# A change to a kernel

A Trainium2 kernel in Tile. Each change is traced through the code before it is run; then its result is given, and at the end why.

## The inputs

From the reference program:

~~~python
D_MODEL = 2048
BATCH = 1
SEQ = 256
DEPTH = 2
LRU_WIDTH = D_MODEL // 2
LRU_HEADS = 4
LRU_BLOCK = LRU_WIDTH // LRU_HEADS
CONV_WIDTH = 4
LRU_C = 8.0
HGRN_WIDTH = D_MODEL // 2
HGRN_EXPAND = 128
HGRN_HEADS = HGRN_WIDTH // HGRN_EXPAND
HGRN_HEAD_V = HGRN_WIDTH // HGRN_HEADS
HGRN_CHUNK = 64
ATTN_HEADS = 16
HEAD_DIM = D_MODEL // ATTN_HEADS
ROPE_DIM = HEAD_DIM // 4
ROPE_THETA = 500000.0
DILATED_GROUPS = ((128, 1), (512, 4), (2048, 16))
DSWA_BLOCK = 128
D_FF = 4 * D_MODEL
NORM_EPS = 1e-6
N_EVEN = (DEPTH + 1) // 2
N_ODD = DEPTH // 2
IN_SPLITS = (LRU_WIDTH, 2 * LRU_WIDTH, 2 * LRU_WIDTH + HGRN_WIDTH,
             2 * LRU_WIDTH + 2 * HGRN_WIDTH, 2 * LRU_WIDTH + 3 * HGRN_WIDTH)
IN_COLS = 2 * LRU_WIDTH + 4 * HGRN_WIDTH
kernel_name = 'hybrid_rglru_hgrn2_dilated_swa'
F32 = jnp.float32
~~~

The reference program's inputs, by name, type and shape:

~~~text
x: float32 [1, 256, 2048]
positions: int32 [1, 256]
norm_mix: float32 [2, 2048]
norm_mlp: float32 [2, 2048]
final_norm: float32 [2048]
rec_w_in: float32 [1, 2048, 6144]
rec_conv_w: float32 [1, 4, 1024]
rec_conv_b: float32 [1, 1024]
lru_w_a: float32 [1, 4, 256, 256]
lru_b_a: float32 [1, 1024]
lru_w_i: float32 [1, 4, 256, 256]
lru_b_i: float32 [1, 1024]
lru_lambda: float32 [1, 1024]
hgrn_lb_logits: float32 [3, 1024]
hgrn_g_norm: float32 [1, 1024]
rec_w_out: float32 [1, 2048, 2048]
attn_w_qkv: float32 [1, 2048, 6144]
attn_w_o: float32 [1, 2048, 2048]
mlp_w1: float32 [2, 2048, 8192]
mlp_w2: float32 [2, 8192, 2048]
~~~

## The kernel

This version passes the check below. Parts that the changes do not touch are left out, as marked.

~~~python
import math
from contextlib import ExitStack
import numpy as np
import concourse.bass as bass
import concourse.tile as tile
from concourse import mybir
from concourse._compat import with_exitstack
F32 = mybir.dt.float32
F32R = mybir.dt.float32r
BF16 = mybir.dt.bfloat16
I32 = mybir.dt.int32
I8 = mybir.dt.int8
AF = mybir.ActivationFunctionType
OP = mybir.AluOpType
AX = mybir.AxisListType
PSUM = bass.MemoryType.PSUM
P = 128
S = 256
D = 2048
KB = D // P
EPS = 1e-6
LEVELS = (1, 2, 4, 8, 16, 32, 64)
NLEV = len(LEVELS)
COLS = {}
# ... lines 25 to 30 left out
NCOL = _at
TC_ID, TC_LNC, TC_FREQ = 0, 128, 512
NTAB = 528
@with_exitstack
def trunk_kernel(ctx, tc, head, x, xtok, xback, cols, tab, masks, pos, fin, w_in, w_gate, w_out, w_qkv, w_o, w1, w2, out):
    nc = tc.nc
    pool = lambda name, bufs=1, **kw: ctx.enter_context(tc.tile_pool(name=name, bufs=bufs, **kw))
    cst = pool("cst")
    act = pool("act")
    wraw = pool("wraw", 3)
# ... lines 41 to 46 left out
    stream = lambda: tc.high_priority(offset=PRIO)
    urgent = lambda: tc.high_priority(offset=URGENT)
    class InOrder:
        on = False
        def __init__(self, engine):
            self.engine, self.last = engine, []
        def __getattr__(self, name):
            call = getattr(self.engine, name)
            def issue(*args, **kw):
                i = call(*args, **kw)
                if InOrder.on:
                    self.last = [after(i, self.last)]
                return i
            setattr(self, name, issue)
            return issue
    V, A, T = InOrder(nc.vector), InOrder(nc.scalar), nc.tensor
    xall = act.tile([P, KB * S], F32, name="xall")
    xres = xall.rearrange("p (j d) -> p j d", j=2)
    bufa = act.tile([P, KB, 2 * S], F32R, name="bufa")
    class Chunks:
        def __init__(self):
            self.tiles = [act.tile([P, 4, 2 * S], F32R, name=f"bufb{n}") for n in range(4)]
        def __getitem__(self, at):
            k = at[1]
            if isinstance(k, slice):
                n = k.start // 4
                k = slice(k.start - 4 * n, k.stop - 4 * n)
            else:
                n, k = divmod(k, 4)
            return self.tiles[n][(at[0], k) + tuple(at[2:])]
    bufb = Chunks()
    openers = ExitStack()
    opening = openers.enter_context(tc.tile_pool(name="opening", bufs=1))
    both_in = opening.tile([P, 8, S + 512], F32, name="both_in")
    x_in = opening.tile([P, 8, S], F32, name="x_in")
    units = []
    made = {}
    loads, casts = [], []
    def plan(src, n):
        units.extend((src, i) for i in range(n))
    order_of = lambda src, i: ORDERS[0 if src is w1 and i not in (0, 64, ) else 2 if src is w2 and i == 120 else 1]
    def plan2(src, i):
        for what, u in order_of(src, i):
            units.append((src, None if u is None else i + u, what, i))
# ... lines 91 to 107 left out
    at = [0, 0]
    class Weights:
        def __init__(self, raw, step=2048):
            self.raw = raw
            self.hi = whi.tile([P, 2048], F32R, name="hi")
            self.lo = wlo.tile([P, 2048], F32R, name="lo")
            for at in range(0, 2048, step) if step else ():
                self.split(at, step)
        def split(self, at, n, w=None):
            h, l = self.part(at, n)
            if w is None:
                w = self.raw[:, at:at + n]
            else:
                h, l = (t.rearrange("p (k c) -> p k c", c=512) for t in (h, l))
            casts[:] = [after(A.copy(h, w), [])]
            def low():
                i = V.tensor_tensor(l, w, h.bitcast(F32), OP.subtract)
                self.ins = getattr(i, "ins", i)
            if InOrder.on and ticks:
                lows.append(low)
            else:
                low()
        def part(self, at, n):
            return self.hi[:, at:at + n], self.lo[:, at:at + n]
    def fetch():
# ... lines 133 to 137 left out
        with stream():
# ... lines 139 to 141 left out
            r = wraw.tile([P, 2048], F32, name="raw")
            loads[:] = [after(nc.sync.dma_start(r, src[i]), [])]
            made[u] = Weights(r, 2048 if src is w_in else 1024)
    held, waiting, read = {}, [], []
    def combine(u, src, i, what, i0):
        def load(name, j, home=wraw):
            held[name] = home.tile([P, 2048], F32, name="raw" if home is wraw else name)
            nc.sync.dma_start(held[name], src[j])
        def add(to, x, y):
            return V.tensor_tensor(held[to], held[x], held[y], OP.add)
        if what == "a":
            load("t1", i0 + 4, both)
            load("a", i)
            held["s"] = both.tile([P, 2048], F32, name="s")
            i = add("s", "a", "t1")
            if src is w_qkv and i0 == 8:
                after(i, [made[u - 1].ins.name])
        elif what in ("n", "d"):
            load(what, i)
        def make(step=2048):
            made[u] = Weights(held[{"t1": "s", "t2": "s", "t3": "t1", "t4": "s"}.get(what, what)], step)
        ahead = units[u + 1][2:3] if u + 1 < len(units) else ()
        if ahead == ("t2",):
            load("c", i0 + 5)
            nc.gpsimd.dma_start(held["t1"], src[i0 + 5], accum_op=OP.add)
            if (src is w2 and i0 == LATE_SUM) or (src is w1 and i0 == 64):
                make()
                after(add("s", "s", "c"), [made[u].ins.name])
                return
            add("s", "s", "c")
        make(2048 if what != "t2" else 0)
        if what == "t2":
            waiting.append(made[u])
        if what == "c":
            nc.gpsimd.dma_start(held["s"], src[i0 + 1], accum_op=OP.add)
    def fetch_first():
        for u in range(4):
            at[0] += 1
            if u < 2:
                made[u] = Weights(None, 0)
                m = u + 1
                for k in range(4 * u, 4 * u + 4, m):
                    nc.sync.dma_start(both_in[:, k:k + m], head[:, k:k + m])
                    for i in range(k, k + m):
                        args = (bufa[:, i], both_in[:, i, :S], col("nmix0", i))
                        if i:
                            split_to(*args)
                        else:
                            V.tensor_scalar(bufa[:, 0, :S], both_in[:, 0, :S], col("nmix0", 0), None, op0=OP.mult)
                        made[u].split((i - 4 * u) * 512, 512, both_in[:, i:i + 1, S:])
                        if not i:
                            low_to(*args)
                continue
            r = wraw.tile([P, 2048], F32, name="raw")
            src, i = units[u]
            made[u] = Weights(r, 0)
            nc.sync.dma_start(x_in[:, 4 * u - 8:4 * u - 4], x[:, 4 * u - 8:4 * u - 4])
            n = 1024 if u == 2 else 2048
            for m in range(0, 2048, n):
                nc.sync.dma_start(r[:, m:m + n], src[i][:, m:m + n])
            for m in range(2):
                for k in range(4 * u + 2 * m, 4 * u + 2 * m + 2):
                    split_to(bufa[:, k], x_in[:, k - 8], col("nmix0", k))
                made[u].split(1024 * m, 1024)
    ticks, lanes, lows = [], {}, []
    def settle():
        with stream():
            while lows:
                lows.pop(0)()
    def unit(src, i):
        settle()
        u = at[1]
        assert units[u][0] is src and units[u][1] in (None, i), (u, i)
        at[1] += 1
        if u + 2 >= at[0]:
            fetch()
        return made.pop(u)
    chain = []
    def mm(*args, **kw):
        chain[:] = [after(T.matmul(*args, **kw), chain)]
    def turn(out_, in_):
        chain[:] = [after(T.transpose(out_, in_, ident), chain)]
    later, turns, steps = [], [], []
    def flush(due=None):
        todo = later[:due]
        del later[:due]
        for f in todo:
            f()
    def turn_some(age=2):
        for t in turns:
            t[0] += 1
        for _ in range(2):
            if turns and turns[0][0] >= age:
                turns.pop(0)[1]()
    def after(ins, names):
        ins = getattr(ins, "ins", ins)
        for n in names:
            tc.add_manual_dep(ins, n, NOSYNC, reason="order on one engine")
        return ins.name
    tables = {AF.Exp: 0, AF.Tanh: 0, AF.Sigmoid: 1, AF.Sqrt: 2, AF.Sin: 3}
    luts = {"kind": None, "now": [], "before": []}
    spare = cst.tile([P, 1], F32, name="spare")
    def lut(out_, in_, func, **kw):
        i = A.activation(out_, in_, func, **kw)
        if luts["kind"] != tables[func]:
            luts.update(kind=tables[func], before=luts["now"], now=[])
        luts["now"].append(after(i, luts["now"][:1] or luts["before"]))
    def direct(p, w, jobs):
        for blk, mov, first, last in jobs:
            h, l = w.part(blk * P, P)
            mm(p, h, mov[:, :S], start=first, stop=False)
            mm(p, h, mov[:, S:], start=False, stop=False)
            mm(p, l, mov[:, :S], start=False, stop=last)
    def split_to(dst, src, gain=None):
        if gain is None:
            h, l = dst[..., :S], dst[..., S:]
            A.copy(h, src)
            V.tensor_tensor(l, src, h.bitcast(F32), OP.subtract)
        else:
            high_to(dst, src, gain)
            low_to(dst, src, gain)
    def high_to(dst, src, gain):
        A.activation(dst[:, :S], src, AF.Copy, scale=gain)
    def low_to(dst, src, gain):
        V.scalar_tensor_tensor(dst[:, S:], src, gain, dst[:, :S].bitcast(F32), op0=OP.mult, op1=OP.subtract)
    c_ = cst.tile([P, NCOL + 34], F32, name="c_")[:, :NCOL]
    col = lambda n, i=0, w=1: c_[:, COLS[n][0] + i:COLS[n][0] + i + w]
    ones = tmp.tile([P, ONES], F32, name="nr", bufs=1)[:, :P]
    V.memset(ones, 1.0)
    lut(spare, ones[:, :1], AF.Exp)
    warm = psc.tile([P, P], F32, name="po", bufs=1)
# ... lines 273 to 277 left out
    opened = [made[3].ins.name]
    tab_ = cst.tile([P, NTAB], F32, name="tab_")
    msk = cst.tile([P, NLEV + 2, P], I8, name="msk")
    ident = tab_[:, TC_ID:TC_ID + P]
    lnc = tab_[:, TC_LNC:TC_LNC + 384]
    epsc = cst.tile([P, 1], F32, name="epsc")
    V.memset(epsc, EPS)
    class Norm:
        def __init__(self, next=True):
            self.next = next
            self.ss = tmp.tile([P, 2, 4], F32, name="ss", bufs=2)
        def add(self, j, n, at=0, m=512, to=None):
            q = tmp.tile([P, S], F32, name="z").bitcast(BF16)
            A.activation(q[:, :m], xres[:, j, n * 512 + at:n * 512 + at + m], AF.Square,
                         accum_out=self.ss[:, j, n:n + 1] if to is None else to)
        def mean(self):
            m = tmp.tile([P, 2], F32, name="nm2", bufs=2)
            V.tensor_reduce(m, self.ss, AX.X, OP.add)
            V.tensor_scalar(m, m, 1.0 / D, EPS, op0=OP.mult, op1=OP.add)
            return m
        def inv_mean(self):
            m = self.mean()
            V.reciprocal(m, m)
            return m
    def rstd(nrm):
        r = tmp.tile([P, 2], F32, name="nr2", bufs=2)
        rsqrt(r, nrm.mean(), 2)
        return r
    def rsqrt(r, v, n):
        t = tmp.tile([P, n], F32, name=f"rs{n}", bufs=2)
        V.tensor_scalar(t.bitcast(I32), v.bitcast(I32), 1, None, op0=OP.logical_shift_right)
        V.tensor_scalar(r.bitcast(I32), t.bitcast(I32), -1.0, float(0x5F3759DF), op0=OP.mult, op1=OP.add)
        for _ in range(3):
            V.tensor_tensor(t, r, r, OP.mult)
            V.scalar_tensor_tensor(t, t, -0.5, v, op0=OP.mult, op1=OP.mult)
            V.scalar_tensor_tensor(r, t, 1.5, r, op0=OP.add, op1=OP.mult)
    def tokens(src, i0, mov, kgs=(0, 1, 2, 3), by_k=False, behind=(), then=()):
        ks = PAIRED if src is w_o else range(KB)
        ps = [pmm.tile([P, 512], F32, name="p") for _ in range(2)]
# ... lines 317 to 352 left out
    def tick(which):
        for name in which.strip("."):
            if name not in "ab":
                settle()
            with urgent():
                while lanes[name] and next(lanes[name][0], True):
                    lanes[name].pop(0)
        settle()
    def tokens_group(step, rt=None, by_k=False, behind=()):
        ticks[:] = TICKS.get(step, "").split()
        ps = tokens(w_in, 4 * PLACE[step], bufa, by_k=by_k)
        v = vgs.tile([P, 2, 512], F32, name="tk", bufs=7)
        with urgent():
            for j in range(2):
                after(A.activation(v[:, j], ps[j], AF.Copy, scale=1.0 if rt is None else rt[:, j:j + 1]), behind)
        return v
    openers.close()
    vgs = mixers.enter_context(tc.tile_pool(name="vgs", bufs=1))
    wk = mixers.enter_context(tc.tile_pool(name="wk", bufs=2))
    fetch()
    halfs = [after(nc.sync.dma_start(xres[:, 0], xtok[:, 0]), loads)]
    m = tmp.tile([P, 2], F32, name="nm2", bufs=2)
    squares = act.tile([P, 8, S], F32, name="bufb3")
    def square(j):
        q = squares[:, 4 * j:4 * j + 4].rearrange("p m s -> p (m s)").bitcast(BF16)
        return after(A.activation(q, xres[:, j], AF.Square, accum_out=m[:, j:j + 1]), casts[-1:] if j else [])
# ... lines 379 to 385 left out
    rt = tmp.tile([P, 2], F32, name="nr2", bufs=2)
# ... lines 387 to 389 left out
    sp = cst.tile([P, 8], F32, name="sp")
    lam = col("lam", 0, 8)
    e1 = cst.tile([P, 8], F32, name="e1")
    e2 = cst.tile([P, 8], F32, name="e2")
    e3 = cst.tile([P, 8], F32, name="e3")
    after(V.scalar_tensor_tensor(e1, lam, -1.0, lam, op0=OP.mult, op1=OP.min), opened)
    lut(e1, e1, AF.Exp)
    V.tensor_scalar(e2, e1, 2.0, None, op0=OP.add)
# ... lines 398 to 406 left out
    V.scalar_tensor_tensor(sp, e3, 2.0, sp, op0=OP.mult, op1=OP.add)
    sp8 = cst.tile([P, 8], F32, name="sp8")
    V.tensor_scalar(sp8, sp, -8.0, None, op0=OP.mult)
    sp4 = cst.tile([P, 8], F32, name="sp4")
    V.tensor_scalar(sp4, sp, -4.0, None, op0=OP.mult)
    lb = cst.tile([P, 8], F32, name="lb")
    omlb = cst.tile([P, 8], F32, name="omlb")
    ex = cst.tile([P, 24], F32, name="ex")
# ... lines 415 to 426 left out
    def rotary():
        room = wk.tile([P, 128], F32, name="room", bufs=1)
# ... lines 429 to 431 left out
        cosT, sinT = (cst.tile([P, 2, 32], F32, name=name) for name in ("cosT", "sinT"))
# ... lines 433 to 436 left out
        MAGIC = 12582912.0
        V.tensor_scalar(cos, ang, 1.0 / (2.0 * math.pi), None, op0=OP.mult)
        V.tensor_scalar(cos, cos, MAGIC, None, op0=OP.add)
        V.tensor_scalar(cos, cos, MAGIC, None, op0=OP.subtract)
# ... lines 441 to 445 left out
        PI = float(np.nextafter(np.float32(math.pi), np.float32(0)))
# ... lines 447 to 459 left out
    def turned(name, tiles, at, back=False):
        p = psc.tile([P, 2, S], F32, name=name, bufs=2 if name == "pl" else 1)
        for i, (z, m) in enumerate(zip(tiles, at)):
            for j in range(2):
                to = p[:, i, j * P:j * P + P]
                turn(to[:, ::-1] if back and j else to, z[:, j, m * P:m * P + P])
        return p
    def hgrn(c2):
        g, at = c2 // 2, 2 * (c2 % 2)
        bank = "pt" if at else "pd"
        heads = (2 * c2, 2 * c2 + 1)
        slot = 2048 * (c2 % 2)
# ... lines 472 to 489 left out
        kc = wk.tile([P, 2, P], F32, name="kc", bufs=2)
        def gather(c):
            pairs_ = lambda t: t.rearrange("p h (n two c) -> p h n two c", two=2, c=c)
            for j in range(2):
                A.copy(pairs_(kc)[:, :, :, j], pairs_(keys[j])[:, :, :, j])
        yield
        st = wk.tile([P, 2, 3, P], F32, name="st", bufs=2)
# ... lines 497 to 504 left out
        near = wk.tile([P, 2, 2, P], F32R, name="near", bufs=2)
# ... lines 506 to 510 left out
        while True:
            yield
            if c == 1:
                pd = psc.tile([P, 2, 2, P], F32, name=bank, bufs=1)
            pl = psc.tile([P, 2, P], F32, name="pl", bufs=2)
# ... lines 516 to 547 left out
        po = psc.tile([P, 2, 2, P], F32, name=bank, bufs=1)
# ... lines 549 to 553 left out
        if not at:
            roots[g] = wk.tile([P, 8], F32, name="hs", bufs=2)
        o = wk.tile([P, 2, 2, P], F32, name="ho", bufs=4)
# ... lines 557 to 563 left out
    def finish(g, half):
        if not half:
            hs = roots[g]
            V.tensor_scalar(hs, hs, 1.0 / P, EPS, op0=OP.mult, op1=OP.add)
            roots[g] = wk.tile([P, 8], F32, name="hr", bufs=2)
# ... lines 569 to 571 left out
        for at in pair_:
            o, z = outs[4 * g + at], done[f"g{g}"][:, :, at * P:at * P + P]
            s = tmp.tile([P, S], F32, name="z").rearrange("p (j c) -> p j c", j=2)
# ... lines 575 to 581 left out
        if g and not half:
            bufb.tiles[3] = act.tile([P, 4, 2 * S], F32R, name="bufb3")
# ... lines 584 to 587 left out
    xc = wk.tile([P, 8, S], F32, name="xc", bufs=1)
    ones_r = wk.tile([P, P], F32R, name="ones_r", bufs=1)
    A.activation(ones_r, ident, AF.Identity, scale=0.0, bias=1.0)
    def lru_in(n, half):
        b0 = 4 * n + 2 * half
        p = turned("po", [done[f"x{n}"]] * 2, (2 * half, 2 * half + 1), back=True)
        for i in range(2):
            b = b0 + i
            A.activation(xc[:, b], p[:, i], AF.Identity, bias=col("conv_b", b), scale=col("conv_w", 24 + b))
            for t in range(3):
                V.scalar_tensor_tensor(xc[:, b, 3 - t:], p[:, i, :S - 3 + t], col("conv_w", 8 * t + b),
                                       xc[:, b, 3 - t:], op0=OP.mult, op1=OP.add)
            yield
        split_to(bufb[:, b0:b0 + 2], xc[:, b0:b0 + 2])
        yield
    def lru_gates(gp):
        w = unit(w_gate, gp)
        room = rooms[gp] = act.tile([P, 8, S], F32, name="bufb3")
        for m in range(4):
            b = 4 * gp + m
            p = psc.tile([P, 512], F32, name="pl", bufs=2) if m % 2 else pmm.tile([P, 512], F32, name="p")
            for gate in range(2):
                direct(p[:, gate * S:gate * S + S], w,
                       [(gate * 8 + 2 * m + k, bufb[:, (b // 2) * 2 + k], k == 0, k == 1) for k in range(2)])
            with urgent():
                for gate, bname in enumerate(("b_a", "b_i")):
                    lut(room[:, 4 * gate + m], p[:, gate * S:gate * S + S], AF.Sigmoid, bias=col(bname, b))
# ... lines 615 to 635 left out
    def lru_gelu(n):
        y = done[f"y{n}"]
        q = outs[f"y{n}"] = vgs.tile([P, 2, 512], F32, name="tk", bufs=7)
        for j in range(2):
            A.activation(q[:, j], y[:, j], AF.Square, scale=math.sqrt(0.044715))
            V.scalar_tensor_tensor(q[:, j], q[:, j], 1.0, y[:, j], op0=OP.add, op1=OP.mult)
            lut(q[:, j], q[:, j], AF.Sigmoid, scale=2.0 * math.sqrt(2.0 / math.pi))
            V.tensor_tensor(y[:, j], y[:, j], q[:, j], OP.mult)
            yield
    def lru_out(n, half):
        b0 = 4 * n + 2 * half
        p = turned("pt" if half else "pd", [done[f"y{n}"]] * 2, (2 * half, 2 * half + 1), back=True)
        z = outs[f"y{n}"][:, half].rearrange("p (i s) -> p i s", i=2)
        V.tensor_tensor(z, p, xc[:, b0:b0 + 2], OP.mult)
        split_to(bufb[:, b0:b0 + 2], z)
        yield
    def reload():
        for j in range(2):
            nc.sync.dma_start(xres[:, j], xtok[:, j])
# ... lines 655 to 659 left out
    InOrder.on = True
# ... lines 661 to 667 left out
    both = formx = pair = formh = None
    pairs = ExitStack()
    def open_pairs(layer):
        pool_ = pairs.enter_context(tc.tile_pool(name=f"pair{layer}", bufs=1))
        return pool_, pool_.tile([P, 4, 2, 512], F32R, name="formh")
    def close_mixers():
        nonlocal both, formx, pair, formh
        mixers.close()
        both = ctx.enter_context(tc.tile_pool(name="both", bufs=1))
        formx = both.tile([P, 4, 2, 512], F32R, name="formx")
        pair, formh = open_pairs(0)
# ... lines 679 to 681 left out
    def part_forms(f, k, m, at, src):
        hi, lo = (f[:, k:k + m, h].rearrange("p m (f c) -> p m f c", f=4)[:, :, at] for h in range(2))
        A.copy(hi, src)
        V.tensor_tensor(lo, src, hi.bitcast(F32), OP.subtract)
    def combos(s1, s2, s3, s4, a11, a21, a12, a22):
        V.tensor_tensor(s1, a21, a22, OP.subtract)
        V.tensor_tensor(s3, a11, a21, OP.subtract)
        V.tensor_tensor(s2, s1, a11, OP.subtract)
        V.tensor_tensor(s4, a12, s2, OP.add)
    def add_res(ps, n, nrm, scale=None):
        at = slice(n * 512, n * 512 + 512)
        with urgent():
            for j in range(2):
                V.scalar_tensor_tensor(xres[:, j, at], ps[j], 1.0 if scale is None else scale[:, j:j + 1],
                                       xres[:, j, at], op0=OP.mult, op1=OP.add)
                if nrm:
                    nrm.add(j, n)
    def to_features(n, gname, forms=None):
        def work(half):
            k = 4 * n + 2 * half
            with urgent():
                p = psc.tile([P, 2, S], F32, name="pl", bufs=2)
# ... lines 704 to 710 left out
                z = pair.tile([P, 2, 2, P], F32, name="y4" if half else "y21")
# ... lines 712 to 718 left out
    def mixed_forms(m):
        z = pair.tile([P, 2, 2, P], F32, name="y1", bufs=2)
        b = bufb[:, 2 * m:2 * m + 2].bitcast(F32)
        V.tensor_tensor(z.rearrange("p i j c -> p i (j c)"), b[..., :S], b[..., S:], OP.add)
        a11, a21, a12, a22 = (z[:, i, j] for i in range(2) for j in range(2))
        combos(a22, a11, a21, a12, a11, a21, a12, a22)
        part_forms(formh, m, 1, slice(0, 4), z.rearrange("p i j (one c) -> p one (i j) c", one=1))
    def out_project(src, gname, kgs, behind=()):
        nrm = Norm()
        whole = any(src is w for w in (w_out, w_o, ))
        for n in range(2 if whole else 4):
            then = () if not whole else ((((), (), (0,), (1,)), ((2,), (3,), (), ())) if src is w_out else
                                         (((), (), (), (0, 1)), ((), (2,), (3,), ())))[n]
            add_res(tokens(src, 4 * n, bufb, kgs, src is w_o and not n, () if n else behind, then), n, nrm)
            to_features(n, gname, formx if n < 2 else None)
        if whole:
            second(0, 2, nrm, 1.0, -1.0, lambda n: to_features(n, gname, None), None, src)
        return nrm
    def blocks(src, i0, n0, mov, forms, events, final):
        plain = lambda j, k: (mov[:, k, j * P:j * P + P], mov[:, k, S + j * P:S + j * P + P])
        form = lambda f, k: (forms[:, k, 0, f * P:f * P + P], forms[:, k, 1, f * P:f * P + P])
        side = {"a": lambda i: plain(0, 2 * i), "d": lambda i: plain(0, 2 * i + 1), "t4": lambda i: plain(1, 2 * i + 1),
                "t1": lambda i: form(3, i), "t2": lambda i: form(0, i), "t3": lambda i: form(1, i),
                "c": lambda i: form(2, i)}
        alpha, delta, gamma = (pmm.tile([P, 512], F32, name="p") for _ in range(3))
        beta = psc.tile([P, 512], F32, name=("pd" if i0 % 16 else "pt") if src is w_qkv else "po" if n0 else "pd", bufs=1)
        bank = {"a": beta, "t1": alpha, "t2": beta, "c": alpha, "t3": beta, "d": gamma, "t4": beta}
        sums = {(0, 0): gamma, (0, 1): beta, (1, 0): alpha, (1, 1): delta}
        opened = []
        def times(bank, w, get, at=0, m=512, out_=None):
            out_ = bank if out_ is None else out_
            parts = [(i, k, 0) for i in range(4) for k in range(2)] + [(i, 0, 1) for i in range(4)]
            for n, (i, k, low) in enumerate(parts):
                mm(out_, get(i)[k], w.part(i * 512 + at, m)[low], start=not any(b is bank for b in opened),
                   stop=n == 11, skip_group_check=True)
                opened.append(bank)
        plains, did = [0, 0], []
        for what, u in order_of(src, i0 + 4 * n0):
            w = unit(src, None if u is None else i0 + 4 * n0 + u)
            due = len(later)
            did.append(what)
            if what == "t4" and plains[0] == 2:
                times(beta, w, side[what], 0, S, beta[:, :S])
                final(0, 1, beta)
                rest = psc.tile([P, 512], F32, name="pt", bufs=1)
                times(rest, w, side[what], S, S, rest[:, :S])
                events["rest"](rest[:, :S])
            elif what != "n":
                times(bank[what], w, side[what])
                if what in events:
                    events[what](bank[what])
                if what == "t1" and waiting:
                    with stream():
                        w = waiting.pop()
                        w.split(0, 2048)
                        tc.add_manual_dep(w.ins, read[-1], NOSYNC, reason="order on one engine")
            else:
                n, g = divmod(u, 4)
                plains[n] += 1
                for j in (1, 0) if n else (0, 1):
                    times(sums[n, j], w, lambda i, j=j, g=g: plain(j, 4 * g + i))
                    if plains[n] == 2 and (n, j, "t4" in did) != (0, 1, False):
                        final(n, j, sums[n, j])
                flush(due)
            turn_some()
            for f in steps.pop(0) if steps else ():
                f()
    def to_h(n, tiles):
        def work():
            ps = []
            for y in tiles:
                ps.append(psc.tile([P, 4, P], F32, name="pl", bufs=2))
                for i in range(4):
                    turn(ps[-1][:, i], y[:, i * P:i * P + P])
            with urgent():
                for j, p in enumerate(ps):
                    h = bufb[:, 4 * n:4 * n + 4, j * P:j * P + P]
                    A.copy(h, p)
                    V.tensor_tensor(bufb[:, 4 * n:4 * n + 4, S + j * P:S + j * P + P], p, h.bitcast(F32), OP.subtract)
                if n < 2:
                    z = tiles[1].rearrange("p (k c) -> p k c", k=4)
                    A.copy(z, ps[1])
                    t = tiles[0].rearrange("p (k c) -> p k c", k=4)
                    (s2, s4), (a21, a22), (a11, a12) = (
                        [v.rearrange("p (m two) c -> p two m c", two=2)[:, e] for e in range(2)] for v in (t, z, ps[0]))
                    combos(a22, s2, a21, s4, a11, a21, a12, a22)
                    for v, at in ((z, slice(1, 4, 2)), (t, slice(0, 4, 2))):
                        part_forms(formh, 2 * n, 2, at, v.rearrange("p (m two) c -> p m two c", two=2))
        later.append(work)
    def first(i0, n0):
        keep, tiles = {}, {}
        def hold(name, copy, bufs=1):
            def event(bank):
                with urgent():
                    keep[name] = pair.tile([P, 512], F32, name=name, bufs=bufs)
                    i = copy(keep[name], bank)
                    if copy == V.tensor_copy:
                        read[:] = [after(i, [])]
            return event
        def relu2(n, j, y, src):
            A.activation(y, src, AF.Relu)
            A.activation(y, y, AF.Square)
            tiles[n, j] = y
            if (n, 1 - j) in tiles:
                to_h(n0 + n, (tiles[n, 0], tiles[n, 1]))
        def u3(bank):
            with urgent():
                y = keep["y4"]
                V.tensor_tensor(y, y, bank, OP.subtract)
                V.tensor_tensor(y, keep["delta"], y, OP.add)
                relu2(1, 1, y, y)
        def final(n, j, bank):
            with urgent():
                if (n, j) == (1, 1):
                    keep["delta"] = bank
                elif (n, j) == (0, 1):
                    y = pair.tile([P, 512], F32, name="y21")
                    relu2(0, 1, y, bank)
                else:
                    y = keep["y2" if n else "y1"]
                    V.tensor_tensor(y, bank, y, OP.subtract if n else OP.add)
                    relu2(n, j, y, y)
        blocks(w1, i0, n0, bufa, formx, {"a": hold("y1", A.copy, 2), "t1": hold("y4", V.tensor_copy), "t2": hold("y2", A.copy),
                                             "t3": u3}, final)
    def second(i0, n0, nrm, r2, r2n, done, gains, src=w2):
        def to_x(bank, j, n, r, last):
            at = slice(n * 512, n * 512 + 512)
            with urgent():
                r = r if isinstance(r, float) else r[:, j:j + 1]
                read[:] = [after(V.scalar_tensor_tensor(xres[:, j, at], bank, r, xres[:, j, at],
                                                        op0=OP.mult, op1=OP.add), [])]
                if nrm and last:
                    nrm.add(j, n, 0, S if ending and (j, n) == (1, LAST) else 512)
        ending = nrm and not nrm.next
        ends = {}
        def rest(bank):
            x_ = xres[:, 1, LAST * 512 + S:LAST * 512 + 512]
            with urgent():
                V.scalar_tensor_tensor(x_, bank, r2[:, 1:2], x_, op0=OP.mult, op1=OP.add)
                nrm.add(1, LAST, S, S, nrm.rest)
        if ending and n0:
            nrm.rest = tmp.tile([P, 2], F32, name="r2n", bufs=2)[:, :1]
            ends["rest"] = rest
        def u2(bank):
            to_x(bank, 0, n0 + 1, r2n, False)
            if gains:
                gains()
        def u3(bank):
            to_x(bank, 1, n0 + 1, r2n, True)
            done(n0 + 1)
        blocks(src, i0, n0, bufb, formh,
               {"a": lambda b: to_x(b, 0, n0, r2, False), "t1": lambda b: to_x(b, 1, n0 + 1, r2, False),
                "t2": u2, "t3": u3, **ends},
               lambda n, j, b: to_x(b, j, n0 + n, r2, (n, j) != (1, 1)))
        done(n0)
    def mlp(layer, nrm, nxt, gname):
        fing = []
        def gains():
            for n, name in enumerate(("y1", "y1", "y2", "y4")):
                fing.append(pair.tile([P, 512], F32, name=name, bufs=2 if n < 2 else 1))
                nc.gpsimd.dma_start(fing[n], bass.AP(tensor=fin.tensor, offset=fin.offset + 512 * n,
                                                     ap=[[0, P], [1, 512]]))
        r2 = nrm.inv_mean()
        r2n = tmp.tile([P, 2], F32, name="r2n", bufs=2)
        V.tensor_scalar(r2n, r2, -1.0, None, op0=OP.mult)
        if not gname:
            lut(spare, epsc, AF.Sqrt)
        for q in range(4):
            ends = nxt if q == 3 else None
            def done(n):
                if ends is None:
                    return
                if gname:
                    to_features(n, gname, formx if n < 2 else None)
                elif n != LAST:
                    def gain(n=n, at=slice(n * 512, n * 512 + 512)):
                        for j in range(2):
                            V.tensor_tensor(xres[:, j, at], xres[:, j, at], fing[n], OP.mult)
                    if n < 2:
                        turns.append([-3, gain])
                    else:
                        with urgent():
                            gain()
            for n in (0, 2):
                first(layer * 64 + q * 16, n)
            for n in (0, 2):
                second(layer * 64 + q * 16, n, ends, r2, r2n, done, gains if ends and not gname and not n else None)
        return fing
    nrm = out_project(w_out, "nmlp0", (2, 3, 0, 1))
# ... lines 908 to 910 left out
    vgs = mixers.enter_context(tc.tile_pool(name="vgs1", bufs=1))
    wk = mixers.enter_context(tc.tile_pool(name="wk2", bufs=2))
    def rope(t):
        t = t.rearrange("p j (h d) -> p j h d", d=P)
        a = tmp.tile([P, S], F32, name="z").rearrange("p (j h d) -> p j h d", j=2, h=4)
        cos, sin = (angles[name][:, :, None, :] for name in ("cos", "sin"))
        for half in range(2):
            at, other = (slice(16 * h, 16 * h + 16) for h in (half, 1 - half))
            V.tensor_tensor(a[..., at], t[..., other], sin[..., at].to_broadcast([P, 2, 4, 16]), OP.mult)
        t = t[..., :32]
        V.tensor_tensor(t, t, cos.to_broadcast([P, 2, 4, 32]), OP.mult)
        V.tensor_tensor(t, t, a, OP.add)
    def columns(i0, name, bufs, turned=False):
        v = vgs.tile([P, 2, 2, 512], F32, name=name, bufs=bufs)
        early = i0 == 0
        def hold(n, j, vector=False, scale=not early):
            def event(bank):
                with urgent():
                    if not vector:
                        if scale:
                            A.activation(v[:, j, n], bank, AF.Copy, scale=rt[:, j:j + 1])
                        else:
                            A.copy(v[:, j, n], bank)
                        return
                    i = (V.tensor_scalar(v[:, j, n], bank, rt[:, j:j + 1], None, op0=OP.mult) if scale else
                         V.tensor_copy(v[:, j, n], bank))
                    read[:] = [after(i, [])]
            return event
        def add(n, j, bank, op, scale=True):
            with urgent():
                if early:
                    args = (v[:, j, n], bank) if op == OP.subtract and n and j else (bank, v[:, j, n])
                    i = V.tensor_tensor(v[:, j, n], *args, op)
                    if scale:
                        A.activation(v[:, j, n], v[:, j, n], AF.Copy, scale=rt[:, j:j + 1])
                else:
                    r, op = (rtn, OP.add) if op == OP.subtract and n and j else (rt, op)
                    i = V.scalar_tensor_tensor(v[:, j, n], bank, r[:, j:j + 1], v[:, j, n], op0=OP.mult, op1=op)
                lastv[:] = [after(i, [])]
        def final(n, j, bank):
            if (n, j) == (0, 1):
                hold(0, 1, False, True)(bank)
            elif (n, j) == (1, 0):
                add(n, j, bank, OP.subtract)
            else:
                add(n, j, bank, OP.add, not n)
        def u3(bank):
            add(1, 1, bank, OP.subtract)
        blocks(w_qkv, i0, 0, bufa, formx, {"a": hold(0, 0), "t1": hold(1, 1, True), "t2": hold(1, 0), "t3": u3}, final)
        if turned:
            with urgent():
                for n in range(2):
                    rope(v[:, :, n])
            return v
        return v.rearrange("p j n c -> p j (n c)")
    def attend(hd, z):
        qk = room[:, hd % 3]
        q, k = qk[:, :S], qk[:, S:]
        at = slice((hd % 4) * P, (hd % 4) * P + P)
        def turned():
            with urgent():
                p = psc.tile([P, 512], F32, name="pl", bufs=2)
                for n in range(2):
                    for j in range(2):
                        turn(p[:, n * S + j * P:n * S + j * P + P], z[:, j, n, at])
                A.copy(qk, p)
        def scores():
            with urgent():
                ps_ = psc.tile([P, 384], F32, name="pl", bufs=2)
                mm(ps_[:, :P], q[:, :P], k[:, :P], start=True, stop=True)
                mm(ps_[:, P:], q[:, P:], k, start=True, stop=True)
                s = wk.tile([P, 384], F32, name="as", bufs=2)
                V.scalar_tensor_tensor(s, ps_, P ** -0.5, lnc, op0=OP.mult, op1=OP.add)
                nm = wk.tile([P, 2], F32, name="nm", bufs=2)
                ll = wk.tile([P, 2], F32, name="ll", bufs=2)
# ... lines 986 to 993 left out
        def weights():
            s = made_s.pop(hd)
            with urgent():
                pt = psc.tile([P, 384], F32, name="pl", bufs=2)
# ... lines 998 to 1001 left out
                else:
                    if hd % 4 == 0:
                        held_t[hd // 4] = vgs.tile([P, 4, 512], F32, name="qk", bufs=2)
# ... lines 1005 to 1007 left out
        def mixed(name="po", bufs=1):
            vg, st = vgroups[hd // 8], made_t.pop(hd)
            if hd == 12:
                bufb.tiles[3] = act.tile([P, 4, 2 * S], F32R, name="bufb3")
            vs = slice((hd % 8) * P, (hd % 8) * P + P)
            with urgent():
                po = psc.tile([P, S], F32, name=name, bufs=bufs)
                mm(po, vg[:, 0, vs], st[:, :S], start=True, stop=False, skip_group_check=True)
                mm(po[:, P:], vg[:, 1, vs], st[:, S:], start=False, stop=True, skip_group_check=True)
                split_to(bufb[:, hd], po)
        return turned, scores, weights, mixed
    made_s, made_t, held_t = {}, {}, {}
    room = act.tile([P, 4, 512], F32, name="bufb3")
    with urgent():
        rt = rstd(nx1)
        rtn = tmp.tile([P, 2], F32, name="r2n", bufs=2)
# ... lines 1024 to 1039 left out
    def handover():
        nonlocal pair, formh
        mixers.close()
        pair, formh = open_pairs(1)
# ... lines 1044 to 1051 left out
    early = slice(LAST * 512, LAST * 512 + S)
    with urgent():
        for j in range(2):
            m = tmp.tile([P, 1], F32, name="fm", bufs=2)
            r = tmp.tile([P, 1], F32, name="fr", bufs=2)
            t = tmp.tile([P, 1], F32, name="ft", bufs=2)
# ... lines 1058 to 1067 left out
            h = tmp.tile([P, 2], F32, name="nr2", bufs=2)[:, :1]
# ... lines 1069 to 1074 left out
        for j in range(2):
            def scale(e, n, at=0, w=512, gain=False):
                x_ = xres[:, j, n * 512 + at:n * 512 + at + w]
                if gain:
                    V.scalar_tensor_tensor(x_, x_, rr[j], fing[n][:, at:at + w], op0=OP.mult, op1=OP.mult)
                elif e is A:
                    A.activation(x_, x_, AF.Copy, scale=rr[j])
                else:
                    V.tensor_scalar(x_, x_, rr[j], None, op0=OP.mult)
            def store(e, n, blocks):
                at = slice(n * 512, (n + blocks) * 512)
                e.dma_start(out[:, j, at], xres[:, j, at])
# ... lines 1087 to 1104 left out
LAST = 2
LATE_SUM = 56
PRIO = 150
URGENT = 400
ORDER = "v0 x0 x1 q0 G0 f0 q1 f1 G1 v1 g0 y0 g1 y1"
TICKS = {
# ... lines 1111 to 1118 left out
    "g1": "ab d abc . abd c . d",
    "y1": "d c dd c . d . .",
    "o0": "c . . c c . . .",
}
PLACE = {step: n for n, step in enumerate(step for step in ORDER.split() if step[0] != "G")}
WARM = 10
ONES = 240
PLACES = ((2, 3, 5, 6), (2, 5, 8, 9), (3, 7, 10, 11), (4, 9, 12, 13))
LINE = 64
SCRATCH = 4096
_A = (("a", 0), ("t1", 4))
_B = (("t2", 5), ("c", None))
_C = (("t3", None), ("d", 1), ("n", 2), ("t4", None), ("n", 3))
ORDERS = (_A + (("n", 6),) + _B + (("n", 7),) + _C, _A + (("n", 7),) + _B + (("n", 6),) + _C,
          _A + (("n", 7),) + _B + (("n", 6), ("t3", None), ("d", 1), ("n", 2), ("n", 3), ("t4", None)))
NOSYNC = mybir.DependencyInfo(mybir.DependencyClass.NoSync, mybir.DependencyReason.DATA)
def _tables():
    ident = np.eye(P, dtype=np.float32)
    q = np.arange(S)[:, None]
    k = np.arange(S)[None, :]
    d = q - k
    c = ((d >= 0) & (d <= 128)).astype(np.int32) + ((d >= 0) & (d % 4 == 0)) + ((d >= 0) & (d % 16 == 0))
    lnc = np.where(c > 0, np.log(np.maximum(c, 1)), -1e30).astype(np.float32)
    half = 16
    e = np.arange(half, dtype=np.float32) * np.float32(2.0 / 32)
    freq = (np.float32(1.0) / np.power(np.float32(500000.0), e, dtype=np.float32)).astype(np.float32)
    tab = np.zeros((P, NTAB), np.float32)
    tab[:, :P] = ident
    tab[:, TC_LNC:TC_LNC + P] = lnc[:P, :P]
    tab[:, TC_LNC + P:TC_LNC + 384] = lnc[P:]
    tab[:, TC_FREQ:] = freq
    masks = np.zeros((P, NLEV, P), np.int8)
    s = np.arange(P)[:, None]
    for lv, c_ in enumerate(LEVELS):
        col = np.arange(64)[None, :]
        for j in range(2):
            masks[:, lv, 64 * j:64 * j + 64] = (s // (2 * c_) == col // c_) & (s // c_ % 2 == j)
    return tab, masks
PAIRED = (0, 2, 4, 6, 1, 3, 5, 7) + tuple(range(8, KB))
def _layout(a):
    n = np.asarray
    blk = lambda w, nb=P: n(w).reshape(w.shape[0] // P, P, w.shape[1] // nb, nb)
    def toks(w, order=range(KB)):
        b = n(w).reshape(KB, P, -1)[list(order)].reshape(4, 4, P, w.shape[1] // 512, 512)
        return b.transpose(3, 0, 2, 1, 4).reshape(-1, P, 2048)
# ... lines 1164 to 1170 left out
    def gate(w):
        return n(w).reshape(2, 2, 2, P, 2, P).transpose(0, 3, 1, 4, 2, 5).reshape(2, P, 8, P)
# ... lines 1173 to 1175 left out
    w_qkv = [v_[:8]]
# ... lines 1177 to 1179 left out
    w1 = np.concatenate([toks(n(w)[:, q * 2048:q * 2048 + 2048], PAIRED) for w in a["mlp_w1"] for q in range(4)])
# ... lines 1181 to 1199 left out
def kernel(**inputs):
# ... lines 1201 to 1204 left out
    arrays, args = {}, []
    for name, a in _layout(inputs).items():
        arrays[f"in_{name}"] = a
        args.append(nc.dram_tensor(f"in_{name}", a.shape, mybir.dt.from_np(a.dtype), kind="ExternalInput").ap())
    args.append(nc.dram_tensor("out_0", (P, 2, D), F32, kind="ExternalOutput").ap())
# ... lines 1210 to 1215 left out
~~~

## The check

Each version is built for the chip and then run in the instruction-level simulator with its race detector on. The run must end, and the outputs must be finite and agree with the reference within bounds. A version can fail by a data race, a semaphore race, a deadlock, NaN or inf, wrong values, a read of memory that it has not written, or a refusal by the build. The simulator fills memory that was never written with NaN and refuses most reads of bytes that still belong to an earlier tile. Tile gives a tile its slot at its first write; tiles of one tag take their slots in the order in which the code first writes them, while other ready work may be reordered; a deadlock over slots is found when the kernel is built.

## Change 1, to the kernel above

~~~diff
--- before.py
+++ after.py
@@ -142,7 +142,7 @@
             r = wraw.tile([P, 2048], F32, name="raw")
             loads[:] = [after(nc.sync.dma_start(r, src[i]), [])]
             made[u] = Weights(r, 2048 if src is w_in else 1024)
-    held, waiting, read = {}, [], []
+    held, waiting = {}, []
     def combine(u, src, i, what, i0):
         def load(name, j, home=wraw):
             held[name] = home.tile([P, 2048], F32, name="raw" if home is wraw else name)
@@ -752,6 +752,10 @@
                 mm(out_, get(i)[k], w.part(i * 512 + at, m)[low], start=not any(b is bank for b in opened),
                    stop=n == 11, skip_group_check=True)
                 opened.append(bank)
+        def seed(to, bank):
+            with urgent():
+                A.copy(to, bank)
+            opened.append(to)
         plains, did = [0, 0], []
         for what, u in order_of(src, i0 + 4 * n0):
             w = unit(src, None if u is None else i0 + 4 * n0 + u)
@@ -765,17 +769,19 @@
                 events["rest"](rest[:, :S])
             elif what != "n":
                 times(bank[what], w, side[what])
-                if what in events:
+                if what == "a":
+                    seed(gamma, beta)
+                elif what == "t1":
+                    seed(delta, alpha)
+                elif what in events:
                     events[what](bank[what])
                 if what == "t1" and waiting:
                     with stream():
-                        w = waiting.pop()
-                        w.split(0, 2048)
-                        tc.add_manual_dep(w.ins, read[-1], NOSYNC, reason="order on one engine")
+                        waiting.pop().split(0, 2048)
             else:
                 n, g = divmod(u, 4)
                 plains[n] += 1
-                for j in (1, 0) if n else (0, 1):
+                for j in range(2):
                     times(sums[n, j], w, lambda i, j=j, g=g: plain(j, 4 * g + i))
                     if plains[n] == 2 and (n, j, "t4" in did) != (0, 1, False):
                         final(n, j, sums[n, j])
@@ -807,14 +813,10 @@
         later.append(work)
     def first(i0, n0):
         keep, tiles = {}, {}
-        def hold(name, copy, bufs=1):
-            def event(bank):
-                with urgent():
-                    keep[name] = pair.tile([P, 512], F32, name=name, bufs=bufs)
-                    i = copy(keep[name], bank)
-                    if copy == V.tensor_copy:
-                        read[:] = [after(i, [])]
-            return event
+        def u2(bank):
+            with urgent():
+                keep["y2"] = pair.tile([P, 512], F32, name="y2")
+                A.copy(keep["y2"], bank)
         def relu2(n, j, y, src):
             A.activation(y, src, AF.Relu)
             A.activation(y, y, AF.Square)
@@ -825,28 +827,26 @@
             with urgent():
                 y = keep["y4"]
                 V.tensor_tensor(y, y, bank, OP.subtract)
-                V.tensor_tensor(y, keep["delta"], y, OP.add)
                 relu2(1, 1, y, y)
         def final(n, j, bank):
             with urgent():
                 if (n, j) == (1, 1):
-                    keep["delta"] = bank
-                elif (n, j) == (0, 1):
-                    y = pair.tile([P, 512], F32, name="y21")
-                    relu2(0, 1, y, bank)
+                    keep["y4"] = pair.tile([P, 512], F32, name="y4")
+                    A.copy(keep["y4"], bank)
+                elif not n:
+                    y = pair.tile([P, 512], F32, name="y21" if j else "y1", bufs=1 if j else 2)
+                    relu2(0, j, y, bank)
                 else:
-                    y = keep["y2" if n else "y1"]
-                    V.tensor_tensor(y, bank, y, OP.subtract if n else OP.add)
+                    y = keep["y2"]
+                    V.tensor_tensor(y, bank, y, OP.subtract)
                     relu2(n, j, y, y)
-        blocks(w1, i0, n0, bufa, formx, {"a": hold("y1", A.copy, 2), "t1": hold("y4", V.tensor_copy), "t2": hold("y2", A.copy),
-                                             "t3": u3}, final)
+        blocks(w1, i0, n0, bufa, formx, {"t2": u2, "t3": u3}, final)
     def second(i0, n0, nrm, r2, r2n, done, gains, src=w2):
         def to_x(bank, j, n, r, last):
             at = slice(n * 512, n * 512 + 512)
             with urgent():
                 r = r if isinstance(r, float) else r[:, j:j + 1]
-                read[:] = [after(V.scalar_tensor_tensor(xres[:, j, at], bank, r, xres[:, j, at],
-                                                        op0=OP.mult, op1=OP.add), [])]
+                V.scalar_tensor_tensor(xres[:, j, at], bank, r, xres[:, j, at], op0=OP.mult, op1=OP.add)
                 if nrm and last:
                     nrm.add(j, n, 0, S if ending and (j, n) == (1, LAST) else 512)
         ending = nrm and not nrm.next
@@ -867,8 +867,7 @@
             to_x(bank, 1, n0 + 1, r2n, True)
             done(n0 + 1)
         blocks(src, i0, n0, bufb, formh,
-               {"a": lambda b: to_x(b, 0, n0, r2, False), "t1": lambda b: to_x(b, 1, n0 + 1, r2, False),
-                "t2": u2, "t3": u3, **ends},
+               {"t2": u2, "t3": u3, **ends},
                lambda n, j, b: to_x(b, j, n0 + n, r2, (n, j) != (1, 1)))
         done(n0)
     def mlp(layer, nrm, nxt, gname):
@@ -923,40 +922,28 @@
     def columns(i0, name, bufs, turned=False):
         v = vgs.tile([P, 2, 2, 512], F32, name=name, bufs=bufs)
         early = i0 == 0
-        def hold(n, j, vector=False, scale=not early):
-            def event(bank):
-                with urgent():
-                    if not vector:
-                        if scale:
-                            A.activation(v[:, j, n], bank, AF.Copy, scale=rt[:, j:j + 1])
-                        else:
-                            A.copy(v[:, j, n], bank)
-                        return
-                    i = (V.tensor_scalar(v[:, j, n], bank, rt[:, j:j + 1], None, op0=OP.mult) if scale else
-                         V.tensor_copy(v[:, j, n], bank))
-                    read[:] = [after(i, [])]
-            return event
-        def add(n, j, bank, op, scale=True):
+        def hold(n, j, bank, scale=True):
+            with urgent():
+                if scale:
+                    A.activation(v[:, j, n], bank, AF.Copy, scale=rt[:, j:j + 1])
+                else:
+                    A.copy(v[:, j, n], bank)
+        def add(j, bank, r, op):
             with urgent():
                 if early:
-                    args = (v[:, j, n], bank) if op == OP.subtract and n and j else (bank, v[:, j, n])
-                    i = V.tensor_tensor(v[:, j, n], *args, op)
-                    if scale:
-                        A.activation(v[:, j, n], v[:, j, n], AF.Copy, scale=rt[:, j:j + 1])
+                    args = (v[:, j, 1], bank) if j else (bank, v[:, j, 1])
+                    i = V.tensor_tensor(v[:, j, 1], *args, OP.subtract)
+                    A.activation(v[:, j, 1], v[:, j, 1], AF.Copy, scale=rt[:, j:j + 1])
                 else:
-                    r, op = (rtn, OP.add) if op == OP.subtract and n and j else (rt, op)
-                    i = V.scalar_tensor_tensor(v[:, j, n], bank, r[:, j:j + 1], v[:, j, n], op0=OP.mult, op1=op)
+                    i = V.scalar_tensor_tensor(v[:, j, 1], bank, r[:, j:j + 1], v[:, j, 1], op0=OP.mult, op1=op)
                 lastv[:] = [after(i, [])]
         def final(n, j, bank):
-            if (n, j) == (0, 1):
-                hold(0, 1, False, True)(bank)
-            elif (n, j) == (1, 0):
-                add(n, j, bank, OP.subtract)
+            if (n, j) == (1, 0):
+                add(0, bank, rt, OP.subtract)
             else:
-                add(n, j, bank, OP.add, not n)
-        def u3(bank):
-            add(1, 1, bank, OP.subtract)
-        blocks(w_qkv, i0, 0, bufa, formx, {"a": hold(0, 0), "t1": hold(1, 1, True), "t2": hold(1, 0), "t3": u3}, final)
+                hold(n, j, bank, not (early and n))
+        blocks(w_qkv, i0, 0, bufa, formx, {"t2": lambda bank: hold(1, 0, bank, not early),
+                                             "t3": lambda bank: add(1, bank, rtn, OP.add)}, final)
         if turned:
             with urgent():
                 for n in range(2):
@@ -1128,9 +1115,9 @@
 SCRATCH = 4096
 _A = (("a", 0), ("t1", 4))
 _B = (("t2", 5), ("c", None))
-_C = (("t3", None), ("d", 1), ("n", 2), ("t4", None), ("n", 3))
-ORDERS = (_A + (("n", 6),) + _B + (("n", 7),) + _C, _A + (("n", 7),) + _B + (("n", 6),) + _C,
-          _A + (("n", 7),) + _B + (("n", 6), ("t3", None), ("d", 1), ("n", 2), ("n", 3), ("t4", None)))
+_C = (("t3", None), ("n", 2), ("t4", None), ("n", 3))
+ORDERS = (_A + (("d", 1), ("n", 6)) + _B + (("n", 7),) + _C, _A + (("d", 1), ("n", 7)) + _B + (("n", 6),) + _C,
+          _A + (("d", 1), ("n", 7)) + _B + (("n", 6), ("t3", None), ("n", 2), ("n", 3), ("t4", None)))
 NOSYNC = mybir.DependencyInfo(mybir.DependencyClass.NoSync, mybir.DependencyReason.DATA)
 def _tables():
     ident = np.eye(P, dtype=np.float32)
~~~

### Trace

1. Hunks in order.
   - `read` is dropped from `held, waiting, read`.
   - `blocks` gains `seed(to, bank)`: `A.copy` from one PSUM bank to another, and `to` is appended to `opened`. After `a` it fills gamma from beta; after `t1` it fills delta from alpha.
   - The deferred split under `what == "t1" and waiting` loses its manual dependency.
   - The `n` loop takes j as 0, 1 for both values of n.
   - `first`: `hold` goes; `y4` is now written in `final(1, 1)`, `y1` and `y21` in `final(0, j)`.
   - `second`: the events for `a` and `t1` go.
   - `columns`: `hold` and `add` are rewritten.
   - `ORDERS`: `("d", 1)` moves from behind `t3` to directly behind `t1`, in all three orders.

2. `read` removed. Its writers were `hold` in `first`, `to_x` and the `hold` in `columns`; its reader was the `add_manual_dep` line. All of these are changed in the diff. No printed use remains, so no name is undefined there.

3. `seed`, legality. ScalarE may read and write PSUM, the dtype is F32, and the shape is [128, 512], one bank. Tile orders the copy after the beta matmuls and the later beta matmuls after the copy. This closes for operands and sharing.

4. Do the matmuls add to the seed? After `opened.append(to)`, `start=not any(b is bank for b in opened)` is False for gamma and delta, so no matmul clears the bits there. The Trainium skill's PSUM page says that ScalarE writes leave the written-bits alone, and that a matmul without the first flag adds where the bit is set and overwrites where it is clear. The outcome therefore depends on the earlier tile in that bank. A previous `blocks` tile was written over all 512 columns and leaves every bit set. In `lru_gates`, `direct` writes columns 0 to 255 with a start, then 256 to 511 with another start, which clears the whole bank's bits; the first half is left clear. `tokens` comes between, but its matmul lines are left out, as is the `pmm` buffer count. This stays a possible hazard, not a shown one.

5. Arithmetic. Gamma was d + n2 + n3, then `y1` (the a product) was added; now it starts from a. Delta was n6 + n7, then t1 minus the beta bank at t3 was added; now it starts from t1, is copied to `y4`, and the beta bank at t3 is subtracted. Both agree with the former sums. In `second`, adding a and t1 to `xres` separately becomes part of the gamma and delta sums with the same factor r. In `columns`, `final(1, 1)` holds the unscaled sum when `early`, and `add(1, ...)` subtracts and then scales; otherwise it uses `rtn` with ADD. These agree too.

6. Is `y4` written before `u3`? In order 0, n6 and n7 both precede `t3`, so `plains[1] == 2` at n7 and `final(1, 1)` has run. Order 1 has n7, then n6, both before `t3`; order 2 is the same. `y2` is written at `t2`, ahead of `final(1, 0)`. This closes by the tuples.

7. The moved `d` and the prefetch. When does the deferred split of `t2` run? In `combine`, `make(2048 if what != "t2" else 0)` makes the t2 weights with step 0, and `for at in range(0, 2048, step) if step else ()` then splits nothing. The object goes to `waiting`. Its `hi` and `lo` are written only by the line in `blocks` under `if what == "t1" and waiting:`. So the t2 unit must be fetched no later than the `unit` call for t1.

8. How far ahead is a unit fetched? `unit` takes `u = at[1]` and calls `fetch` if `u + 2 >= at[0]`. Let the block's `a` be unit 100, entering with `at[0] = 102`: 102 >= 102 fetches unit 102 and `at[0]` becomes 103. Unit 101 gives 103 >= 103 and fetches 103. So the call for u fetches u + 2. An extra explicit `fetch()` only makes the condition false once and the lead settles back: `fetch_first` sets `at[0]` to 4, the explicit call makes it 5, and at u = 2, 4 >= 5 is false; at u = 3, 5 >= 5 fetches unit 5, again u + 2. The body of `fetch` is partly left out; its printed part handles one `u`, and `combine` takes one unit's fields.

9. Former order: a = 100, t1 = 101, n = 102, t2 = 103. The call for t1 fetches 103, `waiting` gets t2, and the split runs after t1's matmuls. That matches the passing code's condition, so the count of two agrees with it.

10. New order: a = 100, t1 = 101, d = 102, n = 103, t2 = 104. The call for t1 fetches 103, the `n` unit, whose `combine` sees `ahead == ("t2",)`, loads `c` and adds it into `s`. `waiting` is empty in the block's first trip, so nothing is split. The call for d fetches 104: t2 joins `waiting`. For d, `what == "t1"` is false; for n the other branch runs. At 104 `unit` pops the weights and `times(beta, w, side["t2"])` reads `w.part(...)` of `hi` and `lo`.

11. Does anything else write these tiles before that? `split` is called from the constructor (step 0 here), from `fetch_first` (units 0 to 3 only) and from the `waiting` line. `lows` holds only work queued by `split`. No printed line writes them. In the next block, `t1` pops this old t2 and splits it, after its matmuls were issued; that block's own t2 again arrives at its `d`. The miss repeats in every block of w_out, w1, w2, w_qkv and w_o, as all three orders have the same first five places up to n6 or n7.

12. Could Tile cover this by waiting for the later write? The write comes after the read in program order, so it is a write after a read and cannot feed it. The slot comes at the first write, so the matmul reads a tile with no written bytes. The first such read is in the `second(0, 2, ...)` call for `w_out`.

13. Remaining places. `d` is loaded from its own `src[i]`, and the accumulating DMA after `c` reads DRAM into `s`, so moving `d` changes no weight value. `wraw` still receives one raw tile per a, d, n and c load.

14. Weighing. The fetch lead of two leaves t2 unsplit when its matmuls are issued, on every schedule; this ranks above the written-bits question of step 4, which depends on unseen lines. The forecast is a failure at the first t2 matmul, reading `hi` and `lo` that were never written. A refusal at build time for the same read is the next likeliest form.

Verdict before the run: it reads memory that it has not written, or goes out of bounds (chance of passing: 9 in 100).

### Result

The version deadlocked.

~~~text
DeadlockException: Deadlock detected!
Tile t1_3563 (needed by I-3564, InstDMACopy from kernel.py::149) is waiting for a slot of tag 't1' (without tag= or offset=, a tile's tag is its name) of pool 'both' (bufs=1); all of that tag's slots are held by t1_3248.
Tile s_3252 (needed by I-3253, InstTensorTensor from kernel.py::56) is waiting for a slot of tag 's' (without tag= or offset=, a tile's tag is its name) of pool 'both' (bufs=1); all of that tag's slots are held by s_2927.
Tile raw_3336 (needed by I-3337, InstDMACopy from kernel.py::149) is waiting for a slot of tag 'raw' (without tag= or offset=, a tile's tag is its name) of pool 'wraw' (bufs=3); all of that tag's slots are held by raw_3250, raw_3315, raw_3334.
If the tiles on a line above must be live at the same time, raise bufs= for their tag or give some of them another tag.
  line 1197, in kernel: with tile.TileContext(nc, schedule_with_timeline_sim=True) as tc:
~~~

## Trying a fix

Step 10 found it: t2 now joins `waiting` at d. Its split, traced at the next block's t1, still reads s_2927, and it first writes t2's `hi` and `lo` behind that block's t1 split, which reads s_3252; tiles of one tag take their slots in the order in which the code first writes them, and tag `s` has one slot. The waits for t1_3563 and raw_3336 likely follow.

~~~diff
--- before.py
+++ after.py
@@ -776,5 +776,5 @@
                 elif what in events:
                     events[what](bank[what])
-                if what == "t1" and waiting:
+                if what == "d" and waiting:
                     with stream():
                         waiting.pop().split(0, 2048)
~~~

All three orders now run t1, d, n, t2, so the call for d fetches t2 and the split after d's matmuls writes `hi` and `lo` before t2 is used. It also reads `s` before the fetch of c accumulates into it, so the slot is freed in time. The main remaining risk is the seeds' written-bits, which rest on earlier full-width matmuls in the `pmm` banks; unseen tag counts weigh less. A pass is more likely than not. Chance of passing: 72 in 100.

The patched version passed the check.

The pass confirms that the split after d's matmuls removes the cycle. It also writes `hi` and `lo` before t2 is used. The patch cures the fault, keeps the whole change, and adds no manual dependency. The seeds' written-bits passed with it but were not tested alone. The message does not name the split, so its reading of `s_2927` rests on the code. The patched version was not run on a chip.

## Why change 1 failed

The rule comes from the check and the code: a tile of a one-slot tag can be replaced only after its last reader, and tiles of one tag take their slots in the order in which the code first writes them. A last reader that itself first writes a tile, and in that order stands behind work that needs the replacement, closes a cycle. Before the change, t2 was fetched at the call for t1, and the test behind t1's matmuls split it in the same trip, ahead of the next `s`.

On a chip. The build stops while the instructions are being ordered, so no program exists and nothing reaches a chip.

The trace in hindsight. Step 11 saw the decisive fact, "In the next block, `t1` pops this old t2 and splits it", but did not ask what that split reads. It reads `s`, and `held["s"] = both.tile(...)` with `bufs=1`, together with the order in which the code first writes the tiles `hi` and `lo`, showed the cycle.

Step 14 ranked the unwritten read first, in the run or as a refusal by the build, and did not weigh a deadlock over slots, which stops the build before any matmul runs. That read is a real second fault in the failing version (not run); it is absent from the patched version, where the split writes `hi` and `lo` before t2's matmuls.

Step 13 is false in "moving `d` changes no weight value". The accumulate after `c` is issued before the late split, so that split would read the t4 sum (not run). In the patched version the split comes first.

Step 4's seed question rests on left-out lines; the patched version passed the check with the same `seed`.

To carry over. When a unit is inserted into an order that a prefetch lead and a deferred action rely on, recount at which unit the action fires. Then list the tiles it reads, and check whether work that has to come ahead of it, such as earlier first writes of the tags that it writes, needs a newer tile that can only take the slot of one of them.
